# A change to a kernel

A Trainium2 kernel in Tile. Each change is traced through the code before it is run; then its result is given, and at the end why.

## The inputs

From the reference program:

~~~python
D_MODEL = 1024
BATCH = 1
SEQ = 256
DEPTH = 1
GRID_W = 64
CTX_LEN = 256
A_HEADS = 8
A_HEAD_DIM = 64
D_A = A_HEADS * A_HEAD_DIM
LORA_W = 64
LORA_A = 64
LORA_G = 128
B_HEADS = 8
B_HEAD_DIM = 64
D_B = B_HEADS * B_HEAD_DIM
WIN_H = 8
WIN_W = 16
N_EXPERTS = 16
N_GROUPS = 4
EXPERTS_PER_GROUP = N_EXPERTS // N_GROUPS
TOP_K = 2
D_EXPERT = 512
RMS_EPS = 1e-6
GN_EPS = 64e-5
IN_SPLITS = (D_A, D_A, D_A, 2 * LORA_W, 2 * LORA_A, LORA_G, D_B, D_B, D_B, D_MODEL, D_MODEL)
IN_COLS = sum(IN_SPLITS)
IN_OFFSETS = tuple(int(o) for o in np.cumsum(IN_SPLITS)[:-1])
DEPTH_2 = 2
HEAD_DIM = 64
POOL_WIDTH = D_MODEL // 4
POOL_WINDOWS = (2, 4, 8, 16)
N_POOL_GROUPS = len(POOL_WINDOWS)
POOL_GC = POOL_WIDTH // N_POOL_GROUPS
ATTN_WIDTH = D_MODEL - POOL_WIDTH
N_ATTN_HEADS = ATTN_WIDTH // HEAD_DIM
DIL_PATTERNS = ((128, 1), (512, 4), (2048, 16))
HEADS_PER_PATTERN = N_ATTN_HEADS // len(DIL_PATTERNS)
ROT_DIM = HEAD_DIM // 4
ROPE_THETA = 500000.0
BLK = 128
PLE_DIM = 256
def setup_inputs(seed=0):
    out = dict(first_inputs(seed))
    for name, value in second_inputs(seed + 1).items():
        if name != "x":
            out[name + "_2"] = value
    return out
def setup_inputs(seed=0):
    import zlib
    import numpy as np
    out = dict(_drawn_inputs(seed))
    spreads = {}
    factors = {'rw_w_lora_b': 5.422,
     'rw_k_k': 2.828,
     'rw_k_a': 3.783,
     'rw_ln_g': 3.91,
     'rw_ln_b': 7.392,
     'na_q_g': 8.0,
     'na_k_g': 8.0,
     'na_rpb': 3.584,
     'norm1_2': 5.631,
     'pool_scale_2': 5.9,
     'norm2_2': 8.029,
     'norm3_2': 200.0,
     'final_norm_2': 21.448,
     'p_2': 4.937,
     'w_gate_2': 7.021,
     'w_ple_2': 4.935}
    for name, (base, spread) in spreads.items():
        noise = np.random.default_rng([zlib.crc32(name.encode()), seed]).standard_normal(out[name].shape)
        drawn = base * np.exp(spread * noise) if base else spread * noise
        out[name] = jnp.asarray(drawn.astype(out[name].dtype))
    for name, factor in factors.items():
        out[name] = (out[name] * factor).astype(out[name].dtype)
    return out
~~~

## The kernel

This version passes the check below. Parts that the changes do not touch are left out, as marked.

~~~python
import math
from contextlib import ExitStack
import concourse.bass as bass
import concourse.tile as tile
from concourse import mybir
from concourse._compat import with_exitstack
F32 = mybir.dt.float32
F32R = mybir.dt.float32r
F16 = mybir.dt.float16
I32 = mybir.dt.int32
AF = mybir.ActivationFunctionType
ALU = mybir.AluOpType
AX = mybir.AxisListType
PSUM = bass.MemoryType.PSUM
D = 1024
T = 256
P = 128
KD = D // P
CDEC = math.exp(-0.5)
# ... lines 20 to 25 stand in the diff
        'moe_w1', 'moe_w3', 'moe_w2', 'p_2', 'positions_2', 'norm1_2', 'w_in_2', 'pool_w_2',
        'pool_scale_2', 'w_out_2', 'norm2_2', 'w_up_2', 'w_down_2', 'norm3_2', 'w_gate_2', 'w_ple_2',
        'final_norm_2']
_OUTS = [((1, 256, 1024), 'float32')]
# ... lines 30 to 36 stand in the diff
    while live:
        for g in list(live):
            if g[0] <= n:
                try:
                    next(g[1])
                except StopIteration:
                    live.remove(g)
        n += 1
class Pair:
    def __init__(self, hi, lo):
        self.hi, self.lo = hi, lo
    def __getitem__(self, ix):
        return Pair(self.hi[ix], self.lo[ix])
class Kernel:
# ... lines 51 to 54 left out
    def pool(self, st, name, bufs=1, **kw):
        return st.enter_context(self.tc.tile_pool(name=name, bufs=bufs, reuse_waits="tile", **kw))
    def psum(self, st, n=4):
# ... lines 58 to 62 left out
    def bank(self, tag="mm", bufs=None, dtype=F32, name="mm"):
        return self.ps.tile([P, 512], dtype, tag=tag, bufs=bufs or self.nbanks, name=name)
    def rsqrt(self, y, x, pool, shape):
# ... lines 66 to 69 left out
        v.tensor_scalar(t.bitcast(I32), x.bitcast(I32), 1, None, op0=ALU.arith_shift_right)
        v.tensor_scalar(u.bitcast(I32), t.bitcast(I32), -1.0, float(0x5f3759df), op0=ALU.mult, op1=ALU.add)
        if shape[1] == 1:
            v.tensor_scalar(t, x, -0.5, None, op0=ALU.mult)
        for i in range(3):
            if shape[1] == 1:
# ... lines 76 to 81 left out
    def mm3(self, out, l, r, start, stop, **kw):
        mm = self.nc.tensor.matmul
        mm(out, l.hi, r.hi, start=start, stop=False, **kw)
        mm(out, l.hi, r.lo, start=False, stop=False, **kw)
        mm(out, l.lo, r.hi, start=False, stop=stop, **kw)
# ... lines 87 to 93 stand in the diff
        nc.vector.tensor_tensor(lo, src, hi.bitcast(F32), op=ALU.subtract)
        return Pair(hi, lo)
# ... lines 96 to 119 stand in the diff
    def transpose8(self, src, dst_fn, nk=KD, tag="mm", bufs=None):
        for k0 in range(0, nk, 4):
            n = min(4, nk - k0)
            b = self.bank(tag, bufs)
            for j in range(n):
                self.nc.tensor.transpose(b[:, j * P:(j + 1) * P], src[:, (k0 + j) * P:(k0 + j + 1) * P], self.ident)
            dst_fn(k0, n, b[:, :n * P].rearrange("p (k t) -> p k t", t=P))
    def constants(self):
        nc, c = self.nc, self.keep
        self.ones = c.tile([P, 1], F32, name="ones")
        nc.gpsimd.memset(self.ones, 1.0)
        self.ident = c.tile([P, P], F32, name="ident")
        nc.gpsimd.memset(self.ident, 1.0)
        nc.gpsimd.affine_select(self.ident, self.ident, pattern=[[-1, P]], compare_op=ALU.is_equal, fill=0.0,
                                base=0, channel_multiplier=1)
# ... lines 135 to 147 left out
        at = {}
        for name, src, n in plan:
# ... lines 150 to 157 left out
        self.col = {k: self.cols[:, s:s + n] for k, (s, n) in at.items()}
# ... lines 159 to 165 left out
    def modulation(self, q):
# ... lines 167 to 169 left out
        for h in range(2):
            raw = self.wp[0].tile([P, 4, 512], F32, tag="wr", name="wr", bufs=3)
# ... lines 172 to 176 left out
        row = self.tmp.tile([2, 512], F32, tag="mrow", name="mrow", bufs=1)
# ... lines 178 to 184 left out
    def modulation_rest(self, pool):
# ... lines 186 to 193 left out
        for q in range(4, 12):
            acc = pool.tile([P, 512], F32, tag="mra", name="mra", bufs=1)
            for k in range(8):
                raw = pool.tile([P, 512], F32, tag="mr", name="mr", bufs=3)
# ... lines 198 to 219 left out
        row = pool.tile([32, P], F32, tag="mra", name="frow", bufs=1)
# ... lines 221 to 239 left out
        tiles = [pool.tile([P, 512], F32, tag=n, name="gf", bufs=b) for n, b in (("mr", 3),) * 3 + (("mra", 1),)]
# ... lines 241 to 265 left out
        src = [pool.tile([P, 2, D], F32, name=n) for n in ("xin", "cin")]
        for s, n in enumerate(("x", "ctx")):
            nc.sync.dma_start(src[s], a[n][0].rearrange("(s p) d -> p s d", p=P))
        raw = pool.tile([P, KD, 2, 256], F32, name="hraw")
# ... lines 270 to 304 left out
    def proj_tokens(self, src, c0, n, tiles, evac, nk=KD):
        banks = [self.bank() for _ in tiles]
# ... lines 307 to 315 left out
        for _ in self.proj_tokens(src, c0, 512, [xT[:, :, t * P:(t + 1) * P] for t in range(2)], evac):
            pass
    def proj_features(self, src, c0, nblk, parts, evac, nk=KD):
        banks = [self.bank() for _ in range(nblk)]
# ... lines 320 to 337 left out
        nc.gpsimd.iota(ti, pattern=[[0, P]], base=0, channel_multiplier=1)
        nc.gpsimd.iota(si, pattern=[[1, P]], base=0, channel_multiplier=0)
        cell = [c]
        f = lambda n: cell[0].tile([P, P], F32, name=n)
        tt, ts = nc.vector.tensor_tensor, nc.vector.tensor_scalar
# ... lines 343 to 346 left out
        ts(pf, ti, 0.0, None, op0=ALU.add)
        ts(sf, si, 0.0, None, op0=ALU.add)
        self.cum = {}
        for d, (ge_i, ge_e, half) in enumerate(((ALU.is_ge, ALU.is_gt, ALU.is_lt), (ALU.is_le, ALU.is_lt, ALU.is_ge))):
# ... lines 351 to 358 left out
        for j, (mul, add) in enumerate(((1.0, -63.0), (1.0, -64.0), (-1.0, 64.0), (-1.0, 63.0))):
            ts(self.off[:, j:j + 1], pf[:, 0:1], mul * -0.5 * CDEC, add * -0.5 * CDEC, op0=ALU.mult, op1=ALU.add)
            ts(self.offn[:, j:j + 1], pf[:, 0:1], mul * 0.5 * CDEC, add * 0.5 * CDEC, op0=ALU.mult, op1=ALU.add)
        self.half = c.tile([P, 2, 2], F32, name="half")
# ... lines 363 to 366 left out
        for d, (st, inc) in enumerate(((ALU.is_gt, ALU.is_ge), (ALU.is_lt, ALU.is_le))):
# ... lines 368 to 406 left out
    def bc(self, pool, src, name, n=512):
# ... lines 408 to 463 left out
        mm = nc.tensor.matmul
        tt, stt = nc.vector.tensor_tensor, nc.vector.scalar_tensor_tensor
# ... lines 466 to 476 left out
        nc.scalar.activation(th, ba, AF.Tanh, scale=0.5)
# ... lines 478 to 496 left out
        def turn(src, dst):
            b = self.bank()
            for p in range(2):
                nc.tensor.transpose(b[:, p * P:(p + 1) * P], src[:, p * P:(p + 1) * P], self.ident)
            nc.scalar.activation(dst, b[:, 0:256].rearrange("p (a t) -> p a t", a=2), AF.Copy)
# ... lines 502 to 510 left out
        stt(u, tha, 1.0, kk, op0=ALU.add, op1=ALU.mult)
# ... lines 512 to 517 left out
        tt(kh, u, pinv, op=ALU.mult)
# ... lines 519 to 527 left out
        mm, tt = nc.tensor.matmul, nc.vector.tensor_tensor
# ... lines 529 to 532 left out
        half = (slice(0, 64), slice(64, 128))
# ... lines 534 to 537 left out
        st = 2 // nj
# ... lines 539 to 603 left out
    def solve(self, s, d, mk, rr, rq):
        nc, pool = self.nc, self.rp
        mm, tt = nc.tensor.matmul, nc.vector.tensor_tensor
        half = (slice(0, 64), slice(64, 128))
# ... lines 608 to 610 left out
        col = lambda h: slice(64 * h, 64 * h + 64)
# ... lines 612 to 624 left out
        mm(bz, self.id16, i8, start=True, stop=False, skip_group_check=True)
# ... lines 626 to 669 left out
        for j in range(4):
            mm(bz[:, j * P:(j + 1) * P], tT[:, j, :], rq[:, :, j, :], start=(j == 0), stop=False, skip_group_check=True)
        nc.scalar.activation(z0, bz, AF.Copy)
        tt(rr, rr, bv, op=ALU.subtract)
# ... lines 674 to 679 left out
        for j in range(4):
            mm(bz[:, j * P:(j + 1) * P], tT[:, j, :], rq[:, :, j, :], start=False, stop=True, skip_group_check=True)
        nc.scalar.activation(rr, bv, AF.Copy)
        yield
    def rwkv(self, gates, rest):
        units = [(i, d, g) for i in range(4) for d, g in ((0, 0), (1, 0), (0, 1), (1, 1))]
# ... lines 686 to 696 stand in the diff
        self.yaT = Pair(*(self.zp.tile([P, 4, 256], F32R, tag=f"tl{n}", name=f"yaT{n}") for n in "wa"))
        h3 = lambda ap: ap.rearrange("p (h n) -> p h n", n=64)
        b3 = lambda s, k: s[:, :, None].to_broadcast([P, k, 64])
        def norm(t, g):
            fs = slice(256 * g, 256 * g + 256)
            y, w = self.zp.tile([P, 512], F32, tag=("wlb", "alb")[t] + str(g), name="yn").rearrange("p (a n) -> a p n", a=2)
            by = self.spare()
            for p in range(2):
                nc.tensor.transpose(by[:, p * P:(p + 1) * P], self.y[t][:, 256 * g + p * P:256 * g + (p + 1) * P],
                                    self.ident)
# ... lines 707 to 709 left out
            nc.vector.tensor_reduce(mu, h3(by), axis=AX.X, op=ALU.add)
# ... lines 711 to 720 left out
        def turn(t, g, y):
            b = self.spare()
            for p in range(2):
                nc.tensor.transpose(b[:, p * P:(p + 1) * P], y[:, p * P:(p + 1) * P], self.ident)
            self.split_into(self.yaT[:, 2 * g:2 * g + 2, t * P:(t + 1) * P],
                            b[:, 0:256].rearrange("p (k t) -> p k t", k=2))
        todo = [norm(1, 0), norm(0, 0)]
# ... lines 728 to 736 left out
    def split_into(self, dst, src):
        self.nc.scalar.activation(dst.hi, src, AF.Copy)
        self.nc.vector.tensor_tensor(dst.lo, src, dst.hi.bitcast(F32), op=ALU.subtract)
    def na_inputs(self):
        nc, w = self.nc, self.a["w_in"][0]
        tt, ts = nc.vector.tensor_tensor, nc.vector.tensor_scalar
        gq, gk = self.ni.tile([P, 1], F32, name="gq"), self.ni.tile([P, 1], F32, name="gk")
        for g, src in ((gq, "na_q_g"), (gk, "na_k_g")):
            for h in range(2):
                nc.scalar.dma_start(g[64 * h:64 * h + 64, :], self.a[src].rearrange("a n -> n a"))
        ts(gq, gq, 0.125, None, op0=ALU.mult)
# ... lines 748 to 764 left out
        def turn(z, dstT, gain, i):
            self.transpose8(z, lambda k0, n, bb: nc.scalar.activation(
                dstT[:, k0:k0 + n, i * P:(i + 1) * P], bb, AF.Copy, scale=gain), 4, "nn", 2)
        todo = []
        yield from self.proj_tokens(w, 1920, 512, self.tokens(2), normed(self.qT, gq))
        for _ in self.proj_tokens(w, 2432, 512, self.tokens(4), normed(self.kT, gk)):
# ... lines 771 to 773 left out
        for _ in self.proj_tokens(w, 2944, 512, self.tokens(4),
                                  lambda i, b: nc.scalar.activation(self.vb[i], b, AF.Copy)):
# ... lines 776 to 778 left out
    def gates(self, pool):
        nc, w = self.nc, self.a["w_in"][0]
        for q in range(8):
            b = self.bank("gg", 1)
            for k2 in range(4):
                raw = pool.tile([P, 2, 256], F32, tag="wr", name="wr", bufs=3)
# ... lines 785 to 801 left out
                raw = pool.tile([P, 2, 256], F32, tag="wr", name="wr", bufs=3)
# ... lines 803 to 833 left out
        ts, tt = nc.vector.tensor_scalar, nc.vector.tensor_tensor
# ... lines 835 to 838 left out
        nc.gpsimd.iota(ki, pattern=[[1, 64]], base=0, channel_multiplier=0, allow_small_or_imprecise_dtypes=True)
# ... lines 840 to 842 left out
        ts(ji, ji, 0.0, 48.0, op0=ALU.max, op1=ALU.min)
        ts(m, ki, ji, None, op0=ALU.subtract)
        ts(m2, m, 16.0, None, op0=ALU.is_lt)
        ts(m, m, 0.0, None, op0=ALU.is_ge)
        tt(m, m, m2, op=ALU.mult)
# ... lines 848 to 850 left out
    def na(self):
        nc, pool = self.nc, self.tmp
        ts, tt = nc.vector.tensor_scalar, nc.vector.tensor_tensor
# ... lines 854 to 871 left out
        def turn(s, p, q, t):
            if t == 0:
                out["pt", p, q] = pool.tile([P, 4, 256], F32, tag="npt", name="npt", bufs=2)
            pt = out["pt", p, q]
            self.transpose8(s, lambda k0, n, bb: nc.scalar.activation(
                pt[:, k0:k0 + n, t * P:(t + 1) * P], bb, AF.Copy), 4, "nn", 2)
# ... lines 878 to 887 left out
        todo = []
# ... lines 889 to 902 left out
    def merge(self, out):
        nc, a = self.nc, self.a
        tt, stt = nc.vector.tensor_tensor, nc.vector.scalar_tensor_tensor
        next(out)
        ws = [self.weights(a["proj_a"][0][:, q * 512:(q + 1) * 512], 512) for q in range(2)]
        banks = [self.bank() for _ in range(4)]
        def product(q, ks):
            for j in range(4):
                o = banks[2 * q + j // 2][:, 256 * (j % 2):256 * (j % 2) + 256]
                for k in ks:
                    self.mm3(o, ws[q][:, k, j * P:(j + 1) * P], self.yaT[:, k, :], start=(k == 0 and j % 2 == 0),
                             stop=(k == 3), skip_group_check=True)
        for q in range(2):
            product(q, (0, 1))
        for _ in out:
# ... lines 918 to 923 left out
        for q in range(2):
            product(q, (2, 3))
            for j in range(2):
                u = self.gp.tile([P, 512], F32, tag=f"y{j}", name="mu2")
                js = slice(4 * q + 2 * j, 4 * q + 2 * j + 2)
                stt(u, fl(self.gt[:, js, :]), 1.0, banks[2 * q + j], op0=ALU.add, op1=ALU.mult)
                tt(u, u, fl(self.gt[:, 8 + js.start:8 + js.stop, :]), op=ALU.add)
                nc.scalar.activation(fl(mT.hi[:, js, :]), u, AF.Copy)
                nc.gpsimd.tensor_tensor(fl(mT.lo[:, js, :]), u, fl(mT.hi[:, js, :].bitcast(F32)), op=ALU.subtract)
        self.rbank = self.spare()
        self.norm_next(self.fac[:, 8:16], self.rt.tile([P, 8, 256], F32, name="h2raw"))
        def done(t, n, b):
            u = self.gp.tile([P, 512], F32, tag=f"y{t}", name="mo")
            c = slice(n * 512, (n + 1) * 512)
            tt(u, b, m2row[:, c], op=ALU.mult)
# ... lines 939 to 944 stand in the diff
        self.lg = self.rt.tile([P, 2, 16], F32, name="lg")
        for t in range(2):
            stt(self.lg[:, t], self.rbank[:, t * 16:t * 16 + 16], self.rs[t], self.rsh, op0=ALU.mult, op1=ALU.add)
    def router_inputs(self, pool):
        nc = self.nc
        b = self.spare()
        for k in range(8):
            nc.tensor.matmul(b[:, 0:16], self.fac[:, 16 + k:17 + k].to_broadcast([P, P]), self.rw[:, k, :],
                             start=(k == 0), stop=(k == 7))
        self.rsh = pool.tile([P, 16], F32, name="rsh")
        nc.scalar.activation(self.rsh, b[:, 0:16], AF.Copy)
    def router(self, pool):
        nc, a = self.nc, self.a
        tt, ts, stt = nc.vector.tensor_tensor, nc.vector.tensor_scalar, nc.vector.scalar_tensor_tensor
        tl = lambda n, w=16: pool.tile([P, 2, w], F32, name=n)
        sc, sel, pr, gs, g1, ing = tl("sc"), tl("sel"), tl("pr", 24), tl("gs", 4), tl("g1", 1), tl("ing", 4)
        nc.scalar.activation(sc, self.lg, AF.Tanh, scale=0.5)
        stt(sel, sc, 0.5, self.rbh[:, None, :].to_broadcast([P, 2, 16]), op0=ALU.mult, op1=ALU.add)
        ts(sc, sc, 0.5, 0.5, op0=ALU.mult, op1=ALU.add)
# ... lines 964 to 970 left out
        nc.gpsimd.iota(desc, pattern=[[-1, 16]], base=16, channel_multiplier=0, allow_small_or_imprecise_dtypes=True)
# ... lines 972 to 980 left out
        tt(s4, s4, ib, op=ALU.min)
        o1, o2 = tl("o1"), tl("o2")
        first_max(o1, sel, 16)
        stt(sel, o1, NEG, sel, op0=ALU.mult, op1=ALU.add)
        first_max(o2, sel, 16)
        tt(o1, o1, o2, op=ALU.add)
        gate = tl("gate")
        tt(gate, sc, o1, op=ALU.mult)
        nc.vector.tensor_reduce(g1[:, :, 0], gate, axis=AX.X, op=ALU.add)
        nc.vector.reciprocal(g1, g1)
        tt(gate, gate, g1.to_broadcast([P, 2, 16]), op=ALU.mult)
        return gate, o1
    def moe(self, st):
        nc = self.nc
        tt, ts, stt = nc.vector.tensor_tensor, nc.vector.tensor_scalar, nc.vector.scalar_tensor_tensor
        mm = nc.tensor.matmul
        rows = self.pool(st, "rows")
        scrow, shrow, self.m5row = (rows.tile([P, D], F32, name=n) for n in ("scrow", "shrow", "m5row"))
        for i, row in enumerate((scrow, shrow, self.m5row)):
            self.factor_row(row, i + 1)
        pool = self.pool(st, "moe")
        h = Pair(pool.tile([P, 2, D], F32R, name="h2h"), pool.tile([P, 2, D], F32R, name="h2l"))
        for t in range(2):
            xn = self.rt.tile([P, D], F32, tag="xn", name="xn", bufs=2)
            for n in range(2):
                c = slice(512 * n, 512 * n + 512)
                nc.gpsimd.tensor_tensor(xn[:, c], self.x[:, t, c], scrow[:, c], op=ALU.mult)
            nc.scalar.activation(xn, xn, AF.Copy, scale=self.rs[t])
            nc.gpsimd.tensor_tensor(xn, xn, shrow, op=ALU.add)
# ... lines 1010 to 1022 stand in the diff
        mm(b[:, 16:32], ones, mask[:, 0], start=True, stop=False)
        mm(b[:, 16:32], tri, mask[:, 1], start=False, stop=True)
        place = pool.tile([P, 2, 16], F32, name="place")
        placer = pool.tile([P, 2, 16], F32R, name="placer")
# ... lines 1027 to 1127 stand in the diff
        out = []
        for i in range(2):
            for c, n in ((256, 512), (768, 256), (1024, 512), (1536, 256), (1792, 512), (2304, 256), (0, 256)):
                out += self.blocks(a["w_in_2"][i], c, n)
            for n in range(2):
                out += self.blocks(a["w_out_2"][i], 512 * n, 512)
            for f in range(9):
                if f < 8:
                    out += self.blocks(a["w_up_2"][i], 512 * f, 512)
                if f:
                    for n in range(2):
                        out += self.blocks(a["w_down_2"][i][(f - 1) * 512:f * 512], 512 * n, 512, 4)
            for n in range(2):
                out += self.blocks(a["w_ple_2"][i], 512 * n, 512, 2)
                out += self.blocks(a["w_gate_2"][i], 512 * n, 512)
# ... lines 1143 to 1260 stand in the diff
    def second_rotary(self, w):
        nc, a, c = self.nc, self.a, self.keep
        ts, tt, stt = nc.vector.tensor_scalar, nc.vector.tensor_tensor, nc.vector.scalar_tensor_tensor
        pi = w.tile([P, 2], I32, name="posi")
        with nc.allow_non_contiguous_dma("256 positions"):
            nc.gpsimd.dma_start(pi, a["positions_2"][0].rearrange("(t p) -> p t", p=P))
        pf = w.tile([P, 2], F32, name="posf")
        ts(pf, pi, 0.0, None, op0=ALU.add)
        ang, r, q, n = (w.tile([P, 2, 8], F32, name=x) for x in ("ang", "rred", "qred", "nrev"))
        ni = w.tile([P, 2, 8], I32, name="ni")
        for i in range(8):
            ts(ang[:, :, i], pf, float(500000.0 ** (-2.0 * i / 16)), None, op0=ALU.mult)
        ts(ni, ang, 1.0 / (2 * math.pi), None, op0=ALU.mult)
        ts(n, ni, 0.0, None, op0=ALU.add)
# ... lines 1275 to 1284 left out
        tt(q, q, r, op=ALU.max)
        ts(q, q, -1.0, math.pi / 2, op0=ALU.mult, op1=ALU.add)
        nc.scalar.activation(self.cos, q, AF.Sin)
    def second_masks(self, w):
        nc, c = self.nc, self.bc2
        ts, tt = nc.gpsimd.tensor_scalar, nc.gpsimd.tensor_tensor
        iota = lambda out, pattern, base, mul: nc.gpsimd.iota(out, pattern=pattern, base=base, channel_multiplier=mul,
                                                              allow_small_or_imprecise_dtypes=True)
# ... lines 1293 to 1295 left out
        nc.gpsimd.iota(pi, pattern=[[0, 1]], base=0, channel_multiplier=1)
# ... lines 1297 to 1351 left out
        raw = xT[:, ks, t * P:(t + 1) * P] if plain else self.ly.tile([P, 4, P], F32, tag="xraw", name="xraw", bufs=2)
        nc.vector.tensor_tensor(raw, b, g, op=ALU.mult)
# ... lines 1354 to 1372 left out
    def halves(self, src, lT, done, first=None):
        tiles = [lT[:, :, t * P:(t + 1) * P] for t in range(2)]
# ... lines 1375 to 1397 left out
        ts, tt = nc.vector.tensor_scalar, nc.vector.tensor_tensor
        xT, w = self.xT, a["w_in_2"][i]
        tiles = [xT[:, :, t * P:(t + 1) * P] for t in range(2)]
# ... lines 1401 to 1429 left out
        def turn(dst, o):
            for t in range(2):
                for q in range(2):
                    yield
                    b = self.bank("nn")
                    for j in range(3):
                        c = o + 128 * (3 * q + j)
                        nc.tensor.transpose(b[:, j * P:(j + 1) * P], zqk[t][:, c:c + P], self.ident)
                    nc.scalar.activation(dst[:, 3 * q:3 * q + 3, t * P:(t + 1) * P],
                                         b[:, 0:384].rearrange("p (k t) -> p k t", k=3), AF.Copy)
# ... lines 1440 to 1500 left out
        pts, bo, rest = {}, [], {}
# ... lines 1502 to 1539 left out
        tt, stt = nc.vector.tensor_tensor, nc.vector.scalar_tensor_tensor
        xT = self.xT
        acc = [[self.bank("nn") for n in range(2)] for t in range(2)]
        state = {}
        def up(f):
            banks = [self.bank() for _ in range(2)]
            for h in range(2):
                wt = self.weights(a["w_up_2"][i][h * 512:(h + 1) * 512, f * 512:(f + 1) * 512], 512)
                for j in range(4):
                    o = banks[j // 2][:, 256 * (j % 2):256 * (j % 2) + 256]
                    for k in range(4):
                        self.mm3(o, wt[:, k, j * P:(j + 1) * P], xT[:, 4 * h + k, :],
                                 start=(h == 0 and k == 0 and j % 2 == 0), stop=(h == 1 and k == 3), skip_group_check=True)
                    self.tick()
            hd = state[f] = Pair(pool.tile([P, 4, 256], F32R, tag="fh", name="fh", bufs=2),
                                 pool.tile([P, 4, 256], F32R, tag="fl", name="fl", bufs=2))
            for j in range(2):
                u = pool.tile([P, 512], F32, tag="fu", name="fu", bufs=2)
                nc.scalar.activation(u, banks[j], AF.Relu)
                tt(u, u, u, op=ALU.mult)
                d = hd[:, 2 * j:2 * j + 2, :]
                self.split_into(Pair(d.hi.rearrange("p a t -> p (a t)"), d.lo.rearrange("p a t -> p (a t)")), u)
        def down(f):
            hd = state.pop(f)
            for n in range(2):
                wt = self.weights(a["w_down_2"][i][f * 512:(f + 1) * 512, n * 512:(n + 1) * 512], 512)
                for t in range(2):
                    for k in range(4):
                        self.mm3(acc[t][n], hd[:, k, t * P:(t + 1) * P], wt[:, k, :], start=(f == 0 and k == 0),
                                 stop=(f == 7 and k == 3))
                    self.tick()
                    if f == 7:
                        o = self.x[:, t, n * 512:(n + 1) * 512]
                        stt(o, acc[t][n], r2[:, t:t + 1], o, op0=ALU.mult, op1=ALU.add)
                        self.updated(t, n)
# ... lines 1575 to 1586 left out
        stt = nc.vector.scalar_tensor_tensor
# ... lines 1588 to 1595 left out
        state = {}
# ... lines 1597 to 1624 left out
    for _ in gen:
        pass
@with_exitstack
def body(ctx, tc, a, out, dbg=None):
# ... lines 1629 to 1642 left out
        pair = lambda p, n: Pair(*(p.tile([P, 8, 256], F32R, tag=n + i, name=n + i) for i in "hl"))
        hl = pair(hp, "hl")
# ... lines 1645 to 1679 left out
        k.wp = [new(ctx, n, side="right") for n in ("wr", "wh", "wl")]
# ... lines 1681 to 1714 left out
    arrays, args = {}, {}
# ... lines 1716 to 1725 left out
~~~

## The check

Each version is built for the chip and then run in the instruction-level simulator with its race detector on. The run must end, and the outputs must be finite and agree with the reference within bounds. A version can fail by a data race, a semaphore race, a deadlock, NaN or inf, wrong values, a read of memory that it has not written, or a refusal by the build. The simulator fills memory that was never written with NaN and refuses most reads of bytes that still belong to an earlier tile. Tile gives a tile its slot at its first write; tiles of one tag take their slots in the order in which the code first writes them, while other ready work may be reordered; a deadlock over slots is found when the kernel is built.

## Change 1, to the kernel above

~~~diff
--- before.py
+++ after.py
@@ -20,6 +20,7 @@
 RMS_EPS = 1e-6
 GN_EPS = 64e-5
 NEG = -1.0e30
+SLOT = 64
 _INS = ['x', 'c', 'ctx', 'c_ctx', 'mod_w', 'mod_b', 'norm1_g', 'norm2_g', 'w_in', 'rw_w0', 'rw_w_lora_b',
         'rw_a0', 'rw_a_lora_b', 'rw_g_lora_b', 'rw_k_k', 'rw_k_a', 'rw_r_k', 'rw_ln_g', 'rw_ln_b',
         'na_q_g', 'na_k_g', 'na_rpb', 'proj_a', 'proj_b', 'w_out', 'router_w', 'router_bias',
@@ -30,7 +31,6 @@
 SLOTS = 3
 LEAD = 7
 ORDER = (0, 2, 1)
-MORE = 0
 def turns(gens):
     n = 0
     live = list(gens)
@@ -87,7 +87,7 @@
     def split(self, pool, src, shape, tag, bufs=None):
         nc = self.nc
         kw = {} if bufs is None else {"bufs": bufs}
-        ph, pl = pool if isinstance(pool, list) else (pool, pool)
+        ph, pl = pool[:2] if isinstance(pool, list) else (pool, pool)
         hi = ph.tile(shape, F32R, tag=tag + "h", name=tag + "h", **kw)
         lo = pl.tile(shape, F32R, tag=tag + "l", name=tag + "l", **kw)
         nc.scalar.activation(hi, src, AF.Copy)
@@ -96,24 +96,53 @@
     def plan(self, pieces, ahead=2, raws=3):
         self.todo, self.raw, self.ready = list(pieces), [], []
         self.ahead, self.raws = ahead, raws
+        self.held = [0] * len(self.wp)
+        self.turn = 0
+        self.used = []
         self.advance()
+    def room(self, i):
+        return self.held[i] < (self.ahead + 1 if i in (1, 2) else self.raws)
     def advance(self):
-        while self.todo and len(self.raw) < self.raws:
-            src, kt, n = self.todo.pop(0)
-            raw = self.wp[0].tile([P, kt, n], F32, tag="wr", name="wr", bufs=self.raws)
+        while self.todo:
+            src, kt, n = self.todo[0][:3]
+            whole = len(self.todo[0]) > 3
+            i = self.turn if whole else 0
+            if not self.room(i):
+                break
+            self.todo.pop(0)
+            self.held[i] += 1
+            if whole:
+                self.turn = (i + 1) % len(self.wp)
+            raw = self.wp[i].tile([P, kt, n], F32R if i in (1, 2) else F32, tag=("wr", "wh", "wl", "wx")[i], name="wr",
+                                  bufs=self.ahead + 1 if i in (1, 2) else self.raws)
+            raw = raw.bitcast(F32) if i in (1, 2) else raw
             self.nc.sync.dma_start(raw, src.rearrange("(k p) n -> p k n", p=P))
-            self.raw.append((self.key(src), raw, [P, kt, n]))
+            self.raw.append((self.key(src), raw, [P, kt, n], i, whole))
+    def release(self):
+        for i in self.used:
+            self.held[i] -= 1
+        self.used = []
     def prepare(self):
-        while self.raw and len(self.ready) <= self.ahead:
-            key, raw, shape = self.raw.pop(0)
+        self.release()
+        while self.raw and not self.raw[0][4] and self.room(1) and self.room(2):
+            key, raw, shape, _, _ = self.raw.pop(0)
             self.ready.append((key, self.split(self.wp[1:], raw, shape, "w", bufs=self.ahead + 1)))
+            self.held[0] -= 1
+            for i in (1, 2):
+                self.held[i] += 1
             self.advance()
+    def direct(self, src):
+        key, raw, _, i, whole = self.raw.pop(0)
+        assert whole and not self.ready and key == self.key(src), (key, self.key(src))
+        self.used.append(i)
+        return raw
     def key(self, src):
         return str(src.tensor.name), str(src.offset), str(src.ap)
     def weights(self, src, n, kt=4):
         self.prepare()
         key, w = self.ready.pop(0)
         assert key == self.key(src), (key, self.key(src))
+        self.used += [1, 2]
         return w
     def blocks(self, w, c0, n, nk=KD):
         return [(w[h * P:min(h + 4, nk) * P, c0:c0 + n], min(4, nk - h), n) for h in range(0, nk, 4)]
@@ -686,11 +715,7 @@
         self.started = set()
         state = {}
         gens = [(s * LEAD, self.rwkv_slot(s, units[s::SLOTS], state, self.y)) for s in range(SLOTS)]
-        def more(n):
-            for _ in range(n):
-                next(gates)
-                yield
-        turns(gens + [(0, gates), (0, more(MORE)), (0, rest)])
+        turns(gens + [(0, gates), (0, rest)])
     def rwkv_out(self):
         nc = self.nc
         tt, ts = nc.vector.tensor_tensor, nc.vector.tensor_scalar
@@ -939,6 +964,8 @@
             tt(self.x[:, t, c], self.x[:, t, c], u, op=ALU.add)
             self.updated(t, n)
         self.halves(a["w_out"][0], mT, done)
+        self.prepare()
+        self.advance()
         while self.later:
             self.tick()
         self.rs = [self.rstd(t, self.rt) for t in range(2)]
@@ -1010,13 +1037,15 @@
             nc.scalar.activation(h.hi[:, t], xn, AF.Copy)
             nc.gpsimd.tensor_tensor(h.lo[:, t], xn, h.hi[:, t].bitcast(F32), op=ALU.subtract)
         gate, mask = self.router(pool)
-        tri, ones, row = (pool.tile([P, P], F32, name=n) for n in ("tri", "onesq", "slots"))
+        tri, ones = (pool.tile([P, P], F32, name=n) for n in ("tri", "onesq"))
+        row = pool.tile([P, T], F32, name="slots")
         col = pool.tile([P, 1], F32, name="slot")
         idr = pool.tile([P, P], F32R, name="idr")
         nc.gpsimd.memset(ones, 1.0)
-        nc.gpsimd.iota(row, pattern=[[1, P]], base=0, channel_multiplier=0, allow_small_or_imprecise_dtypes=True)
+        nc.gpsimd.iota(row, pattern=[[1, T]], base=0, channel_multiplier=0, allow_small_or_imprecise_dtypes=True)
         nc.gpsimd.iota(col, pattern=[[0, 1]], base=0, channel_multiplier=1, allow_small_or_imprecise_dtypes=True)
-        ts(tri, row, col, None, op0=ALU.is_gt)
+        ts(tri, row[:, 0:P], col, None, op0=ALU.is_gt)
+        ts(col[SLOT:P], col[SLOT:P], -float(SLOT), None, op0=ALU.add)
         nc.vector.tensor_copy(idr, self.ident)
         b = self.bank("mn")
         mm(b[:, 0:16], tri, mask[:, 0], start=True, stop=True)
@@ -1027,101 +1056,108 @@
         stt(place, b[:, 0:32].rearrange("p (t e) -> p t e", t=2), 1.0, mask, op0=ALU.add, op1=ALU.mult)
         ts(place, place, -1.0, None, op0=ALU.add)
         nc.vector.tensor_copy(placer, place)
-        most, more = pool.tile([1, 1], F32, name="most"), pool.tile([1, 1], I32, name="more")
+        left, more = pool.tile([1, 16], I32, name="left"), pool.tile([1, 1], I32, name="more")
         b = self.bank("mn")
         mm(b[:, 0:16], ones, mask[:, 0], start=True, stop=False)
         mm(b[:, 0:16], ones, mask[:, 1], start=False, stop=True)
-        nc.vector.tensor_reduce(most, b[0:1, 0:16], axis=AX.X, op=ALU.max)
-        ts(more, most, -128.0, 0.0, op0=ALU.add, op1=ALU.max)
+        ts(left, b[0:1, 0:16], -float(SLOT), 0.0, op0=ALU.add, op1=ALU.max)
+        nc.vector.tensor_reduce(more, left, axis=AX.X, op=ALU.max)
         self.rst.close()
         self.bc2 = self.pool(self.late, "bc2", side="right")
         self.ly = self.lys[0]
         pool = self.pool(st, "moe2")
-        args = (pool, h, gate, place, placer, idr, row, col)
-        main = self.experts(*args)
+        args = (pool, h, gate, place, placer, idr)
+        main = self.experts(*args, row, col)
         next(main)
-        left = nc.values_load(more, min_val=0, max_val=T)
-        with self.tc.If(left > 0):
-            self.overflow(*args)
+        with self.tc.If(nc.values_load(more, min_val=0, max_val=T - SLOT) > 0):
+            for e in range(16):
+                with self.tc.If(nc.values_load(left[:, e:e + 1], min_val=0, max_val=T - SLOT) > 0):
+                    self.overflow(e, *args, row)
         for _ in main:
             pass
-    def overflow(self, pool, h, gate, place, placer, idr, row, col):
+    def overflow(self, e, pool, h, gate, place, placer, idr, row):
         nc, a = self.nc, self.a
         tt, ts, stt = nc.vector.tensor_tensor, nc.vector.tensor_scalar, nc.vector.scalar_tensor_tensor
         mm = nc.tensor.matmul
-        ts(row, row, 128.0, None, op0=ALU.add)
-        ts(col, col, 128.0, None, op0=ALU.add)
-        acc = [[self.bank("ma", 4) for n in range(2)] for t in range(2)]
-        sel = pool.tile([P, 2, 2, P], F32R, tag="pick", name="pick", bufs=2)
-        hg = pool.tile([P, 8, 2, 256], F32R, tag="hg", name="hg", bufs=2)
-        gs = pool.tile([P, 2], F32, tag="gsl", name="gsl", bufs=2)
-        one = lambda tag, dt=F32R, n=1: pool.tile([P, 512], dt, tag=tag, name=tag, bufs=n)
-        def product(b, lhs, src):
-            for k in range(len(lhs)):
-                raw = one("hu", F32, 2)
-                nc.sync.dma_start(raw, src[k * P:(k + 1) * P])
-                w = Pair(one("yh0"), one("yl0"))
-                self.split_into(w, raw)
-                self.mm3(b, lhs[k], w, start=(k == 0), stop=(k == len(lhs) - 1))
-        for e in range(16):
+        n = T - SLOT
+        parts = ((0, P), (P, n))
+        sel = pool.tile([P, 2, n], F32R, tag="pick", name="pick", bufs=2)
+        hg = pool.tile([P, 8, n], F32, tag="hg", name="hg", bufs=2)
+        gs, col = (pool.tile([P, 2], F32, tag=g, name=g, bufs=2) for g in ("gsl", "osl"))
+        for t in range(2):
+            ts(sel[:, t], row[:, SLOT:T], place[:, t, e:e + 1], None, op0=ALU.is_equal)
+        b = self.bank("mn")
+        for i, (s0, s1) in enumerate(parts):
+            o = slice(0, s1 - s0)
+            nc.gpsimd.iota(col[:, i:i + 1], pattern=[[0, 1]], base=SLOT + s0, channel_multiplier=1,
+                           allow_small_or_imprecise_dtypes=True)
+            for t in range(2):
+                mm(b[o, i:i + 1], sel[:, t, s0:s1].bitcast(F32), gate[:, t, e:e + 1], start=(t == 0), stop=(t == 1))
+            nc.scalar.activation(gs[o, i:i + 1], b[o, i:i + 1], AF.Copy)
+        for k in range(8):
             b = self.bank("mn")
+            for i, part in enumerate((h.hi, h.lo)):
+                for t in range(2):
+                    mm(b[:, 0:n], part[:, t, k * P:(k + 1) * P], sel[:, t], start=(i == t == 0), stop=(i == t == 1))
+            nc.vector.tensor_copy(hg[:, k], b[:, 0:n])
+        def weights(src):
+            raw = pool.tile([P, 512], F32, tag="hT", name="hT", bufs=2)
+            nc.sync.dma_start(raw, src)
+            return raw
+        up = [[self.bank("ma", 4) for _ in range(2)] for _ in range(2)]
+        for k in range(8):
+            for s, w in enumerate(("moe_w1", "moe_w3")):
+                raw = weights(a[w][0, e][k * P:(k + 1) * P])
+                for m in range(4):
+                    mm(up[s][m // 2][:, 256 * (m % 2):256 * (m % 2) + n], raw[:, m * P:(m + 1) * P], hg[:, k],
+                       start=(k == 0 and m % 2 == 0), stop=(k == 7), skip_group_check=True)
+        hd = pool.tile([P, 4, n], F32, tag="hg", name="hg", bufs=2)
+        for m in range(4):
+            b1, b3 = (up[s][m // 2][:, 256 * (m % 2):256 * (m % 2) + n] for s in range(2))
+            nc.scalar.activation(hd[:, m], b1, AF.Tanh, scale=0.5)
+            stt(hd[:, m], hd[:, m], 1.0, b1, op0=ALU.add, op1=ALU.mult)
+            stt(hd[:, m], hd[:, m], 0.5, b3, op0=ALU.mult, op1=ALU.mult)
+        b = self.bank("mn")
+        for t in range(2):
+            mm(b[:, t * P:(t + 1) * P], placer[:, t, e:e + 1].to_broadcast([P, P]), idr, start=True, stop=True)
+        back = [pool.tile([P, 256], F32R, tag="back", name="back", bufs=2) for _ in range(2)]
+        for i in range(2):
+            ts(back[i], b[:, 0:256], col[:, i:i + 1], None, op0=ALU.is_equal)
+        for q in range(2):
+            c = slice(512 * q, 512 * q + 512)
+            bs = [self.bank("mm", 2) for _ in parts]
+            for m in range(4):
+                raw = weights(a["moe_w2"][0, e][m * P:(m + 1) * P, c])
+                for b, (s0, s1) in zip(bs, parts):
+                    mm(b[0:s1 - s0], hd[:, m, s0:s1], raw, start=(m == 0), stop=(m == 3))
+            y = []
+            for i, (s0, s1) in enumerate(parts):
+                o, g = slice(0, s1 - s0), gs[0:s1 - s0, i:i + 1]
+                hi, lo = (pool.tile([P, 512], F32R, tag=f"y{x}{i}", name="yh", bufs=1)[o] for x in "hl")
+                nc.scalar.activation(hi, bs[i][o], AF.Copy, scale=g)
+                stt(lo, bs[i][o], g, hi.bitcast(F32), op0=ALU.mult, op1=ALU.subtract)
+                y += [(i, o, hi), (i, o, lo)]
             for t in range(2):
-                ts(sel[:, t, 0, :], row, place[:, t, e:e + 1], None, op0=ALU.is_equal)
-            for t in range(2):
-                mm(b[:, 0:1], sel[:, t, 0, :].bitcast(F32), gate[:, t, e:e + 1], start=(t == 0), stop=(t == 1))
-            nc.scalar.activation(gs[:, 0:1], b[:, 0:1], AF.Copy)
-            for k in range(8):
                 b = self.bank("mn")
-                for i, part in enumerate((h.hi, h.lo)):
-                    for t in range(2):
-                        mm(b[:, P * i:P * i + P], part[:, t, k * P:(k + 1) * P], sel[:, t, 0, :], start=(t == 0),
-                           stop=(t == 1))
-                nc.vector.tensor_copy(hg[:, k, :, 0:P], b[:, 0:256].rearrange("p (i c) -> p i c", i=2))
-            lhs = [Pair(hg[:, k, 0, 0:P], hg[:, k, 1, 0:P]) for k in range(8)]
-            b1, b3 = (self.bank("mm", 2) for _ in range(2))
-            product(b1, lhs, a["moe_w1"][0, e])
-            product(b3, lhs, a["moe_w3"][0, e])
-            u = one("hu", F32, 2)
-            nc.scalar.activation(u, b1, AF.Tanh, scale=0.5)
-            stt(u, u, 1.0, b1, op0=ALU.add, op1=ALU.mult)
-            stt(u, u, 0.5, b3, op0=ALU.mult, op1=ALU.mult)
-            hd = Pair(pool.tile([P, 4, P], F32R, tag="hdh", name="hdh", bufs=2),
-                      pool.tile([P, 4, P], F32R, tag="hdl", name="hdl", bufs=2))
-            self.transpose8(u, lambda k0, n, b: self.split_into(hd, b), 4, "mn")
-            b = self.bank("mn")
-            for t in range(2):
-                mm(b[:, t * P:(t + 1) * P], placer[:, t, e:e + 1].to_broadcast([P, P]), idr, start=True, stop=True)
-            back = pool.tile([P, 256], F32R, tag="back", name="back", bufs=2)
-            ts(back, b[:, 0:256], col, None, op0=ALU.is_equal)
-            for n in range(2):
-                b = self.bank("mn")
-                product(b, [hd[:, k, :] for k in range(4)], a["moe_w2"][0, e][:, n * 512:(n + 1) * 512])
-                y = Pair(one("yh1"), one("yl1"))
-                nc.scalar.activation(y.hi, b, AF.Copy, scale=gs[:, 0:1])
-                stt(y.lo, b, gs[:, 0:1], y.hi.bitcast(F32), op0=ALU.mult, op1=ALU.subtract)
-                for t in range(2):
-                    mm(acc[t][n], back[:, t * P:(t + 1) * P], y.hi, start=(e == 0), stop=False)
-                    mm(acc[t][n], back[:, t * P:(t + 1) * P], y.lo, start=False, stop=(e == 15))
-        for t in range(2):
-            for n in range(2):
-                self.add_experts(pool, acc, t, n)
-        ts(row, row, -128.0, None, op0=ALU.add)
-        ts(col, col, -128.0, None, op0=ALU.add)
-    def add_experts(self, pool, acc, t, n):
+                for j, (i, o, part) in enumerate(y):
+                    mm(b, back[i][o, t * P:(t + 1) * P], part, start=(j == 0), stop=(j == 3))
+                self.add_experts(pool, b, t, q)
+    def add_experts(self, pool, b, t, n):
         tt = self.nc.vector.tensor_tensor
         c = slice(n * 512, (n + 1) * 512)
         u = pool.tile([P, 512], F32, tag="hu", name="hu", bufs=2)
-        tt(u, acc[t][n], self.m5row[:, c], op=ALU.mult)
+        tt(u, b, self.m5row[:, c], op=ALU.mult)
         tt(self.x[:, t, c], self.x[:, t, c], u, op=ALU.add)
     def expert_pieces(self):
         a = self.a
         out = []
-        for e in range(17):
-            if e < 16:
-                out += self.blocks(a["moe_w1"][0, e], 0, 512) + self.blocks(a["moe_w3"][0, e], 0, 512)
-            if e:
-                for n in range(2):
-                    out += self.blocks(a["moe_w2"][0, e - 1], 512 * n, 512, 4)
+        for g in range(9):
+            es = (2 * g, 2 * g + 1)
+            if g < 8:
+                out += [(a[w][0, e][512 * h:512 * h + 512], 4, 512, 1) for w in ("moe_w1", "moe_w3") for h in range(2)
+                        for e in es]
+            if g:
+                out += [(a["moe_w2"][0, e - 2][:, 512 * n:512 * n + 512], 4, 512, 1) for n in range(2) for e in es]
         return out
     def layer_pieces(self):
         a = self.a
@@ -1143,118 +1179,122 @@
         return out
     def experts(self, pool, h, gate, place, placer, idr, row, col):
         nc, a = self.nc, self.a
-        tt, ts, stt = nc.vector.tensor_tensor, nc.vector.tensor_scalar, nc.vector.scalar_tensor_tensor
+        ts, stt = nc.vector.tensor_scalar, nc.vector.scalar_tensor_tensor
         mm = nc.tensor.matmul
+        half = (slice(0, SLOT), slice(SLOT, P))
         state = {}
         def choose(g):
-            sel = pool.tile([P, 2, 2, P], F32R, tag="pick", name="pick", bufs=2)
+            sel = pool.tile([P, 2, 2, SLOT], F32R, tag="pick", name="pick", bufs=2)
             for t in range(2):
                 for j in range(2):
-                    ts(sel[:, t, j, :], row, place[:, t, 2 * g + j:2 * g + j + 1], None, op0=ALU.is_equal)
-            hg = pool.tile([P, 8, 2, 256], F32R, tag="hg", name="hg", bufs=2)
-            gs = pool.tile([P, 2], F32, tag="gsl", name="gsl", bufs=2)
+                    ts(sel[:, t, j, :], row[:, 0:SLOT], place[:, t, 2 * g + j:2 * g + j + 1], None, op0=ALU.is_equal)
+            hg = pool.tile([P, 8, P], F32, tag="hg", name="hg", bufs=2)
+            gs = pool.tile([P, 1], F32, tag="gsl", name="gsl", bufs=2)
             state["g", g] = sel, hg, gs
         def gates(g):
-            sel, hg, gs = state["g", g]
+            sel, _, gs = state["g", g]
             b = self.bank("mn")
-            for j in range(2):
+            for j, r in enumerate(half):
                 for t in range(2):
-                    mm(b[:, j:j + 1], sel[:, t, j, :].bitcast(F32), gate[:, t, 2 * g + j:2 * g + j + 1],
+                    mm(b[r, 0:1], sel[:, t, j, :].bitcast(F32), gate[:, t, 2 * g + j:2 * g + j + 1],
                        start=(t == 0), stop=(t == 1))
-            nc.scalar.activation(gs, b[:, 0:2], AF.Copy)
-        def gather(g, k):
+            nc.scalar.activation(gs, b[:, 0:1], AF.Copy)
+        def gather(g, q):
             sel, hg, _ = state["g", g]
             b = self.bank("mn")
-            for i, part in enumerate((h.hi, h.lo)):
-                for t in range(2):
-                    mm(b[:, 256 * i:256 * i + 256], part[:, t, k * P:(k + 1) * P],
-                       sel[:, t].rearrange("p j c -> p (j c)"), start=(t == 0), stop=(t == 1))
-            o = hg[:, k].rearrange("p i c -> p (i c)")
-            if k % 2:
+            for k in range(4):
+                c = slice((4 * q + k) * P, (4 * q + k + 1) * P)
+                for i, part in enumerate((h.hi, h.lo)):
+                    for t in range(2):
+                        mm(b[:, k * P:(k + 1) * P], part[:, t, c], sel[:, t].rearrange("p j c -> p (j c)"),
+                           start=(i == t == 0), stop=(i == t == 1))
+            o = hg[:, 4 * q:4 * q + 4].rearrange("p k c -> p (k c)")
+            if q:
                 nc.vector.tensor_copy(o, b)
             else:
                 nc.scalar.activation(o, b, AF.Copy)
-        def up(e, s, h_, b):
-            _, hg, _ = state["g", e // 2]
-            j = slice(P * (e % 2), P * (e % 2) + P)
-            w = (a["moe_w1"], a["moe_w3"])[s][0, e]
-            wt = self.weights(w[h_ * 512:(h_ + 1) * 512, :], 512)
+        def product(b, lT, k0, ws, start, stop):
             for k in range(4):
-                q = 4 * h_ + k
-                self.mm3(b, Pair(hg[:, q, 0, j], hg[:, q, 1, j]), wt[:, k, :], start=(q == 0), stop=(q == 7))
-        def hidden(e, b1, b3):
+                for w, r in zip(ws, half):
+                    mm(b[r], lT[:, k0 + k, r], w[:, k, :], start=(start and k == 0), stop=(stop and k == 3))
+            self.release()
+            self.advance()
+        def up(g, s, h_, b):
+            ws = [self.direct(a[("moe_w1", "moe_w3")[s]][0, 2 * g + j][h_ * 512:(h_ + 1) * 512]) for j in range(2)]
+            product(b, state["g", g][1], 4 * h_, ws, h_ == 0, h_ == 1)
+        def hidden(g, b1, b3):
             u = pool.tile([P, 512], F32, tag="hu", name="hu", bufs=2)
             nc.scalar.activation(u, b1, AF.Tanh, scale=0.5)
             stt(u, u, 1.0, b1, op0=ALU.add, op1=ALU.mult)
             stt(u, u, 0.5, b3, op0=ALU.mult, op1=ALU.mult)
-            state["u", e] = u
-        def turn(e):
-            u = state.pop(("u", e))
-            hd = Pair(pool.tile([P, 4, P], F32R, tag="hdh", name="hdh", bufs=2),
-                      pool.tile([P, 4, P], F32R, tag="hdl", name="hdl", bufs=2))
-            self.transpose8(u, lambda k0, n, b: self.split_into(hd, b), 4, "mn")
-            state["h", e] = hd
-        def spread(e):
+            state["u", g] = u
+        def turn(g):
+            u = state.pop(("u", g))
+            hT = state["h", g] = pool.tile([P, 4, P], F32, tag="hT", name="hT", bufs=2)
+            self.transpose8(u, lambda k0, n, b: nc.scalar.activation(hT, b, AF.Copy), 4, "mn")
+        def spread(g):
             b = self.bank("mn")
             for t in range(2):
-                mm(b[:, t * P:(t + 1) * P], placer[:, t, e:e + 1].to_broadcast([P, P]), idr, start=True, stop=True)
+                for j, r in enumerate(half):
+                    mm(b[r, t * P:(t + 1) * P], placer[:, t, 2 * g + j:2 * g + j + 1].to_broadcast([P, SLOT]), idr,
+                       start=True, stop=True)
             back = pool.tile([P, 256], F32R, tag="back", name="back", bufs=2)
             ts(back, b[:, 0:256], col, None, op0=ALU.is_equal)
-            state["b", e] = back
-        def down(e, n):
-            hd = state["h", e]
-            wt = self.weights(a["moe_w2"][0, e][:, n * 512:(n + 1) * 512], 512)
+            state["b", g] = back
+        def down(g, n):
+            ws = [self.direct(a["moe_w2"][0, 2 * g + j][:, n * 512:(n + 1) * 512]) for j in range(2)]
             b = self.bank("mn")
-            for k in range(4):
-                self.mm3(b, hd[:, k, :], wt[:, k, :], start=(k == 0), stop=(k == 3))
-            gs = state["g", e // 2][2][:, e % 2:e % 2 + 1]
+            product(b, state["h", g], 0, ws, True, True)
+            gs = state["g", g][2]
             y = Pair(pool.tile([P, 512], F32R, tag=f"yh{n}", name="yh", bufs=1),
                      pool.tile([P, 512], F32R, tag=f"yl{n}", name="yl", bufs=1))
             nc.scalar.activation(y.hi, b, AF.Copy, scale=gs)
             stt(y.lo, b, gs, y.hi.bitcast(F32), op0=ALU.mult, op1=ALU.subtract)
             state["y", n] = y
-        def scatter(e, n):
-            back, y = state["b", e], state["y", n]
+        def scatter(g, n):
+            back, y = state["b", g], state["y", n]
             for t in range(2):
-                mm(acc[t][n], back[:, t * P:(t + 1) * P], y.hi, start=(e == 0), stop=False)
-                mm(acc[t][n], back[:, t * P:(t + 1) * P], y.lo, start=False, stop=(e == 15))
+                mm(acc[t][n], back[:, t * P:(t + 1) * P], y.hi, start=(g == 0), stop=False)
+                mm(acc[t][n], back[:, t * P:(t + 1) * P], y.lo, start=False, stop=(g == 7))
         choose(0)
-        for k in range(8):
-            gather(0, k)
+        for q in range(2):
+            gather(0, q)
         yield
         acc = [[self.bank("ma", 4) for n in range(2)] for t in range(2)]
-        for e in range(17):
-            g = e // 2 + 1
-            if e < 16:
-                if e % 2 == 0 and g < 8:
-                    choose(g)
+        for g in range(9):
+            if g < 8:
+                if g < 7:
+                    choose(g + 1)
                 banks = [self.bank("mm", 2) for _ in range(2)]
-            for s in range(2):
-                for h_ in range(2):
-                    if e < 16 and g < 8:
-                        gather(g, 4 * (e % 2) + 2 * s + h_)
-                    if s == 1 and h_ == 0 and 0 < e:
-                        spread(e - 1)
-                    if e < 16:
-                        up(e, s, h_, banks[s])
-                    if s == 0 and e > 1:
-                        scatter(e - 2, h_)
-                if e < 16 and s == 0 and e % 2 == 0:
-                    gates(g - 1)
-            if e == 1:
+                for s in range(2):
+                    for h_ in range(2):
+                        up(g, s, h_, banks[s])
+                        if s == 0 and g > 1:
+                            scatter(g - 2, h_)
+                        if s == 1 and g < 7:
+                            gather(g + 1, h_)
+                    if s == 0:
+                        gates(g)
+                        if g:
+                            spread(g - 1)
+                hidden(g, *banks)
+            if g == 1:
                 self.second_masks(self.lys[0].tile([P, 8, 256], F32R, tag="xTh", name="cmask", bufs=1).bitcast(F32))
-            if e < 16:
-                hidden(e, *banks)
-            if 0 < e:
-                down(e - 1, 0)
-                down(e - 1, 1)
-            if e < 16:
-                turn(e)
+            if g:
+                down(g - 1, 0)
+                down(g - 1, 1)
+            if g < 8:
+                turn(g)
+            if g == 7:
+                for n in range(2):
+                    scatter(6, n)
+                spread(7)
+        self.prepare()
         self.norm_next(self.col["norm1_2"][:, 0:8])
         for n in range(2):
-            scatter(15, n)
+            scatter(7, n)
             for t in range(2):
-                self.add_experts(pool, acc, t, n)
+                self.add_experts(pool, acc[t][n], t, n)
                 self.updated(t, n)
         while self.later:
             self.tick("mn")
~~~

### Trace

1. The hunks, in order.
- `SLOT = 64` is added. `MORE` and `more` go, and with `MORE = 0` that generator did nothing.
- `split` takes `pool[:2]`.
- `plan`, `room`, `advance`, `release`, `prepare`, `direct`, `weights`: counted slots in tags `wr`, `wh`, `wl`. Whole pieces are DMAd straight into all three.
- `merge`: `prepare()` and `advance()` follow `halves`.
- `moe`: `row` is `[P, 256]`, `col` is folded at 64, `left` is `[1,16]` I32, and the Ifs are nested.
- `overflow`: one expert, slots 64 to 255, tags `pick`, `hg`, `gsl`, `osl`, `hT`, `back`, `yh0`, `yl0`, `yh1`, `yl1`; banks `ma`, `mm`, `mn`.
- `add_experts` takes one bank. `expert_pieces` emits expert pairs.
- `experts`: 9 trips over 8 pairs, with halves at partitions 0 and 64.

2. Pool count. `k.wp` has three pools and `self.wp[1:]` has two, so `pool[:2]` changes nothing. `self.turn` runs 0, 1, 2, and the name `wx` is never reached unless an unprinted line extends the list. Tiles are `[P, 4, 512]`, 8 KiB, in each tag, with the bufs of before when `ahead=2, raws=3`. The `plan` call itself is left out.

3. Can whole pieces take the `wh` slots that pending splits need? In the steady state `held[0]=3` and `held[1]=3`, one of the latter popped. `prepare` releases it (2), splits one (3), then `advance` meets the first whole piece W1: `turn=0`, `held[0]=2`, so it is taken and `turn=1`. W2 needs `room(1)`, but `held[1]` is 3, so it breaks. The next two `prepare` calls split the last two ordinary raws and W2 is still refused. After that `self.raw[0][4]` is true and the loop does not run. The ready list drains 3, 2, 1, 0. No ordinary piece is starved.

4. Who fetches W2? The added `self.prepare()` clears the last `used`, giving `held=[1,0,0]`. `self.advance()` takes W2 to `wh`, W3 to `wl`, W4 to `wr`, up to W9: three per pool. `direct` asserts `not self.ready`, which holds when the last `w_out` weights have been popped.

5. Middle trips. `up` pops two, W1 (pool 0) and W2 (pool 1). After `product`, `release` gives `held=[2,2,3]`, and `advance` takes W10 into pool 0 and W11 into pool 1. Then W3 and W4 free pools 2 and 0, and `turn` is 2. The order of freeing equals the order of filling. Each new DMA is written in code after the matmuls that read the slot's old tile, so there is no slot cycle.

6. Order of keys. `expert_pieces` gives, for g, w1 then w3, each h=0 then 1, each for both experts; then w2 of the previous pair by n and e. The ups use s, h_, j and then `down(g-1, 0)` and `down(g-1, 1)`. At g=8 only w2 of experts 14 and 15 remains. The total is 64 + 32 = 96 pieces. Keys match.

7. Return to ordinary pieces. `advance` puts these in `wr` only, behind the last wholes. They cannot split while `raw[0][4]` is true. After `down(7, 1)` the last whole is gone, and `self.prepare()` before `norm_next` splits up to three. The counts close.

8. Column halves. `mm(b[r], lT[:, k0 + k, r], w[:, k, :])` has K=128, M=64, output at partition 0 or 64. The two starts touch quadrants 0-1 and 2-3. The Trainium skill (PSUM page) gives a zero region as bank × written quadrants, so the second start leaves the first group intact. Both groups are on row tile 0; the collision rule concerns different row tiles. The groups interleave without `skip_group_check`; their regions are disjoint, but the group check is not printed. A small risk stays open.

9. `spread` writes `b[64:128]` from F32R operands. The Trainium skill's PSUM page remarks that float32r matmuls force col_grp to 0xf, yet clearing followed the written quadrants. Is an F32R output at partition 64 legal? The TensorE page puts a column tile at 0/32/64/96 and names no dtype exception. The skill does not say that it is refused. This also stays open, and is the more serious of the two. The main products and `gates` use F32 on both sides, including `raw.bitcast(F32)` of F32R tiles, so their dtypes agree.

10. Values. `gather` stacks hi and lo into one sum in F32: 4 matmuls per 128 columns, start only at `i == t == 0`. Each column group ends before the next clears the bits. `hT[:, m, slot]` holds both experts' slots, and `r` picks each half. `tri` reads `col` before the fold by -64 in code order. After it both halves count 0 to 63, matching `spread`. Places above 63 match nothing in the main path, and `overflow` takes 64 to 255.

11. Tile lifetimes. `y` has bufs 1: `down(g-1,n)` writes it, `scatter(g-1,n)` reads it at trip g+1 before `down(g,n)`. For g=7, `scatter(6)` follows `turn(7)`, then `spread(7)`, then `down(7)` at trip 8. `back` has two slots and at most one unread predecessor. `hg(g+1)` is gathered while `hg(g)` is read: two slots. Scatter starts at g=0 and stops at g=7. All close.

12. Is there a slot cycle in `overflow`? `hg(0)` of the main path stays live across the Ifs and takes one of two slots. The overflow `hg` takes the other. `hd`, same tag, first writes from `b1` after all k=0..7 matmuls read that `hg`. Slots come from a free pool, so it reuses the freed one. `pick` has `sel(0)` plus one. `gs(0)` is first written after the Ifs. `acc` comes after `yield`, so `ma` is free. `bs` fills the two `mm` banks.

13. Bytes in `overflow`. Part 2 uses `o = 0:64`: `gs[0:64,1]`, `hi[o]`, `lo[o]` and `back[1][o]` are read, and all are written. `up` puts 192 columns at 0 and 256 of a bank, start only for even m; odd m meets cleared bits and overwrites. The second part's K=64 matmul accumulates onto the same 128 outputs, from row 0. The `osl` iota gives 64+p and 192+p, matching `placer`.

14. `left` is I32 from PSUM row 0, clamped at 0; `more` is a max, not a sum, so no low-precision accumulation. Values reach at most 192 = `T - SLOT`, the bound given. The nested register loads follow the outer If; register use cannot be formed from the printed lines.

15. Space. `hg` shrinks from 16 KiB to 6 KiB per buffer (the overflow shape, `8*192*4`) and `hdh`/`hdl` vanish, against 4 KiB for `hT` and 0.5 KiB for `row`. Net shrinkage.

16. Weighing. No fault follows from the printed lines. The riskiest new access is the pair of half-bank matmuls at partition 64, closed for values by `half = (slice(0, SLOT), slice(SLOT, P))` falling on quadrant edges. What remains is a build refusal over F32R at that column tile, or a refusal over interleaved groups. The forecast is a pass, with refusal by the build as the main alternative.

Verdict before the run: it passes the check (chance of passing: 66 in 100).

### Result

The version deadlocked.

~~~text
DeadlockException: Deadlock detected!
Tile wr_13015 (needed by I-13016, InstDMACopy from kernel.py::119) is waiting for a slot of tag 'wr' (without tag= or offset=, a tile's tag is its name) of pool 'wr' (bufs=3); all of that tag's slots are held by wr_7942, wr_8245, wr_8251.
Tile wr_13017 (needed by I-13018, InstDMACopy from kernel.py::119) is waiting for a slot of tag 'wh' of pool 'wh' (bufs=3); all of that tag's slots are held by wr_8241, wr_8247, wr_8253.
Tile wr_13027 (needed by I-13028, InstDMACopy from kernel.py::119) is waiting for a slot of tag 'wl' of pool 'wl' (bufs=3); all of that tag's slots are held by wr_8243, wr_8249, wr_8255.
Tile pick_8497 (needed by I-8481, BassTileConditionalBlock from kernel.py::1072) is waiting for a slot of tag 'pick' (without tag= or offset=, a tile's tag is its name) of pool 'moe2' (bufs=2); only 1 of that tag's slots is held (by pick_8424), but this control-flow block can't start until as many are free as its body uses.
If the tiles on a line above must be live at the same time, raise bufs= for their tag or give some of them another tag.
  line 1762, in kernel: with _tile.TileContext(nc) as tc:
~~~

## Trying a fix

The pick line holds the root. I-8481 is the outer `tc.If` at line 1072; pick_8497 belongs to its body, and pick_8424 is `sel` of `choose(0)`, written by `next(main)` and held until `gates(0)` after the Ifs. One of two slots is free. `overflow` asks for one `pick` tile, but the change's sixteen nested Ifs put sixteen into the outer body, likely counted up to both slots. The `wr`, `wh`, `wl` lines follow: the held weights are read by `up` after the block. Step 12 allowed `sel(0)` plus one, but the body has sixteen, and the block's start rule refuses those beside `sel(0)`. `hg` has the same slip: `hg(0)` is held while the body writes `hg` and `hd`. The body needs both tags empty at its start. Dropping `next(main)` supplies both; the later loop runs the generator whole.

~~~diff
--- before.py
+++ after.py
@@ -1069,5 +1069,4 @@
         args = (pool, h, gate, place, placer, idr)
         main = self.experts(*args, row, col)
-        next(main)
         with self.tc.If(nc.values_load(more, min_val=0, max_val=T - SLOT) > 0):
             for e in range(16):
~~~

No tile of `experts` is written before the block, so `pick` and `hg` have both slots free at its start, and first writes in code order keep `choose(0)` behind it. No tile or byte is added, and `overflow` no longer alters `row`. What weighs against a pass is a fault hidden so far: registers of the nested Ifs, F32R outputs at partition 64, the interleaved groups, or another tag held across the block by left-out lines. Chance of passing: 72 in 100.

The patched version was refused by the build.

~~~text
DOES NOT COMPILE: (Matmult: I-13149)Source Kernel "kernel:"File "kernel.py",line 1238 [INTERNAL_ERROR] [NCC_IXCG864] ISA check failed
 6# 0x0000561278F8459B in bin/walrus_driver
[cut]
~~~

### A second try, on top of the first

The slot deadlock is gone; a second fault that it hid now shows. The build's ISA check refuses matmul I-13149 at line 1238. Counted from the last hunk, less the dropped line, that is the `mm(b[r, t * P:...` of `spread`, which the change split into `half`. Its operands `placer` and `idr` are F32R, and for j = 1 it writes partitions 64 to 127. The message gives no reason and is cut. The Trainium skill's PSUM page says that float32r matmuls force col_grp to 0xf, so a 64-column tile is the likely ground; step 9 left this open. `gates` and `product` write the same halves with F32 operands. `overflow` spreads over all 128 partitions. `spread` needs F32: `place` and `self.ident` hold the same numbers.

~~~diff
--- before.py
+++ after.py
@@ -1236,5 +1236,5 @@
             for t in range(2):
                 for j, r in enumerate(half):
-                    mm(b[r, t * P:(t + 1) * P], placer[:, t, 2 * g + j:2 * g + j + 1].to_broadcast([P, SLOT]), idr,
+                    mm(b[r, t * P:(t + 1) * P], place[:, t, 2 * g + j:2 * g + j + 1].to_broadcast([P, SLOT]), self.ident,
                        start=True, stop=True)
             back = pool.tile([P, 256], F32R, tag="back", name="back", bufs=2)
~~~

Both operands become F32, as in the half-bank matmuls of `gates` and `product`, which come earlier in the code and were not named. `router_inputs` already uses a broadcast F32 left operand. Slot numbers are small integers and `self.ident` holds ones and zeros, so the sums stay exact, and no tile is added. Still open are the K = 64 F32R matmuls of `overflow`, and races or values in the run that the refusals have kept from showing. Chance of passing: 77 in 100.

The patched version passed the check.

The run confirms that neither the deadlock nor the ISA refusal returns with both patches in; the patched version was not run on a chip. The patches cure both faults. The first patch puts `choose(0)` and the first `gather` calls behind the block. Separate tags for the `pick` and `hg` tiles of `overflow` might let them stay before it, if the space allows. The `hg` count had no run of its own, and which half of `spread` was refused stays open.

## Why change 1 failed

By the first message, a conditional block waits for every slot its body uses, so other tiles written before it and read after it must fit beside them. Before the change, `overflow` allocated `sel`, `hg` and `gs` once, above `for e in range(16)`.

By the second run and its repair, an F32R matmul cannot take at least one of the two half-width column tiles of `spread`, while F32 can take both. The old `spread` wrote `b[:, t * P:(t + 1) * P]`, all 128 partitions.

On a chip. The build stops while the instructions are being ordered, so no program exists and nothing reaches a chip.

The trace in hindsight. Step 12 went wrong. It treats the block as an ordinary instruction stream in which slots rotate, and counts one expert instead of sixteen. Slots for an `If` must be free for the block as a whole. The printed code showed the change: the old `sel = pool.tile(...)` stood above the expert loop, while the new one is reached in each of sixteen calls. The new `hd` under tag `hg` is a second use even within one expert.

The arithmetic of steps 3, 4 and 6 recounts correctly.

Step 9 asked the right question about F32R in `spread` and left it open; the build refused that line, and F32 operands passed. The remark it quotes, that float32r matmuls force col_grp to 0xf, pointed to the danger. Step 16 named this refusal as the main alternative, yet forecast a pass. Its claims that no fault follows from the printed lines and that only a build refusal over F32R or a refusal over the groups remains fall with step 12. The interleaved groups of step 8 and the K=64 matmuls of step 13 stand in the patched version, which the build accepts.

To carry over. For each tag that the body of a conditional block writes, add the slots the whole body uses, nested blocks included and counted up to `bufs`, to those held by tiles that the body does not use, written before the block and last read after it, and compare with `bufs`. Do not count on slots rotating past the live tile. When a change narrows a matmul to part of the columns, check the operand dtype as well as the partitions.
